# A change to a kernel

A Trainium2 kernel in Tile for eight cores. Each change is traced through the code before it is run; then its result is given, and at the end why.

## The inputs

From the reference program:

~~~python
D_MODEL = 2048
BATCH = 1
SEQ = 256
DEPTH = 1
CHUNK = 64
D_BRANCH = D_MODEL // 2
HEAD_DIM = 64
RWKV_HEADS = D_BRANCH // HEAD_DIM
ATTN_HEADS = D_BRANCH // HEAD_DIM
LORA_DECAY = 64
LORA_ICLR = 64
DECAY_SCALE = 0.606531
PAST_CHUNKS = 8
PAST = PAST_CHUNKS * CHUNK
BAND = (PAST_CHUNKS + 1) * CHUNK
REL_CLIP = 256
N_BRANCH = 2
NORM_EPS = 1e-6
GN_EPS = 64e-5
IN_SIZES = (D_BRANCH,) * 8 + (D_MODEL,) * 2
D_IN = sum(IN_SIZES)
kernel_name = "hybrid_rwkv7_chunkattn_gated_block"
_first_inputs = setup_float32
_narrow_inputs = setup_float32
~~~

The reference program's inputs, by name, type and shape, before any split over the cores:

~~~text
x: bfloat16 [1, 256, 2048]
pre_norm_g: bfloat16 [1, 2048]
post_norm_g: bfloat16 [1, 2048]
w_in: bfloat16 [1, 2048, 12288]
mu_rkv: bfloat16 [1, 3, 1024]
mu_wa: bfloat16 [1, 2, 2048]
w0: bfloat16 [1, 1024]
w1: bfloat16 [1, 2048, 64]
w2: bfloat16 [1, 64, 1024]
a0: bfloat16 [1, 1024]
a1: bfloat16 [1, 2048, 64]
a2: bfloat16 [1, 64, 1024]
k_k: bfloat16 [1, 1024]
k_a: bfloat16 [1, 1024]
r_k: bfloat16 [1, 16, 64]
ln_x_g: bfloat16 [1, 1024]
ln_x_b: bfloat16 [1, 1024]
rel_bias: bfloat16 [1, 16, 513]
w_branch_rwkv: bfloat16 [1, 1024, 2048]
w_branch_attn: bfloat16 [1, 1024, 2048]
b_merge: bfloat16 [1, 2, 2048]
w_out: bfloat16 [1, 2048, 2048]
~~~

## The kernel

This version passes the check below.

~~~python
from concourse import mybir
import concourse.bass as bass
BF = mybir.dt.bfloat16
F = mybir.dt.float32
A = mybir.AluOpType
AF = mybir.ActivationFunctionType
X = mybir.AxisListType.X
GROUPS = [list(range(8))]
DECAY = 0.606531
def input_shard_spec():
    a = ("core_a", "core_b", "hbm")
    return {
        "mu_rkv": (None, None, a),
        "w0": (None, a), "a0": (None, a), "k_k": (None, a), "k_a": (None, a),
        "ln_x_g": (None, a), "ln_x_b": (None, a),
        "w2": (None, None, a), "a2": (None, None, a),
        "r_k": (None, a, None), "rel_bias": (None, a, None),
        "w_branch_rwkv": (None, None, a), "w_branch_attn": (None, None, a),
        "b_merge": (None, None, a), "w_out": (None, None, a),
        "post_norm_g": (None, a),
    }
def kernel(tc, ins, outs):
    with tc.sbuf_pool(name="sb", bufs=1) as sb, tc.psum_pool(name="ps", bufs=1) as pp:
        with tc.manual_schedule(engines={mybir.EngineType.PE}):
            _body(tc, ins, outs, sb, pp)
def _body(tc, ins, outs, sb, pp):
    nc = tc.nc
    V, S, P, PE = nc.vector, nc.scalar, nc.gpsimd, nc.tensor
    out = outs[0]
    TAGS = {"w_r": "wr", "evr0": "wr", "w_k": "wk", "eva": "wk",
            "w_qa": "wqa", "evo0": "wqa", "w_ka": "wka", "evo1": "wka"}
    def T(shape, dt, name):
        return sb.tile(shape, dt, name=name, tag=TAGS.get(name, name))
    BUFS = {"c": 2, "pj": 2, "at": 1, "sc": 1, "inv": 2}
    def PS(tag, dt=F):
        return pp.tile([128, 512 if dt == F else 1024], dt, name=tag, tag=tag, bufs=BUFS[tag])
    def mm(o, l, r, start=True, stop=True, **k):
        PE.matmul(o, l, r, start=start, stop=stop, **k)
    gm = T([12, 512], BF, "gm")
    nc.scalar.dma_start(out=gm[0:4, :], in_=ins["pre_norm_g"][0].rearrange("(q c) -> q c", q=4))
    nc.scalar.dma_start(out=gm[4:12, :], in_=ins["mu_wa"][0].rearrange("b (q c) -> (b q) c", q=4))
    xv = ins["x"][0].rearrange("(t p) d -> p t d", p=128)
    xq = [T([128, 2, 512], BF, f"x{q}") for q in range(4)]
    w1a1 = T([128, 2, 16, 64], BF, "w1a1")
    def load_x(q):
        nc.sync.dma_start(out=xq[q][:], in_=xv[:, :, 512 * q:512 * q + 512])
    load_x(0)
    for b, n in enumerate(("w1", "a1")):
        nc.sync.dma_start(out=w1a1[:, b].rearrange("p (q i) c -> p q i c", q=4),
                          in_=ins[n][0].rearrange("(q p i) c -> p q i c", q=4, p=128))
    for q in (1, 2, 3):
        load_x(q)
    pid = nc.sync.partition_id()
    rows = T([32, 128], BF, "rows")
    w2a2 = T([128, 128], BF, "w2a2")
    tiny = [(w2a2[0:64, :], ins["w2"][0]), (w2a2[64:128, :], ins["a2"][0]), (rows[0:3, :], ins["mu_rkv"][0])]
    late = []
    for i, n in enumerate(["w0", "a0", "k_k", "k_a", "ln_x_g", "ln_x_b"]):
        (tiny if i < 3 else late).append((rows[3 + i:4 + i, :], ins[n][:, :]))
    late.append((rows[9:10, :], ins["r_k"].rearrange("o h n -> o (h n)")))
    late.append((rows[10:14, :], ins["b_merge"][0].rearrange("b (t p) -> (b t) p", p=128)))
    wv = ins["w_in"][0].rearrange("(q p i) c -> p q i c", q=4, p=128)
    wg = {}
    def load_w(name, j):
        wg[name] = T([128, 16, 128], BF, "w_" + name)
        for q in range(4):
            nc.sync.dma_start(out=wg[name][:, 4 * q:4 * q + 4], in_=wv[:, q, :, bass.ds(pid * 128 + j * 1024, 128)])
            if late and q % 2:
                for _ in range(2 if len(late) > 1 else 1):
                    o, i = late.pop(0)
                    nc.sync.dma_start(out=o, in_=i)
    load_w("k", 1)
    load_w("v", 2)
    load_w("r", 0)
    load_w("qa", 4)
    load_w("ka", 5)
    load_w("zr", 3)
    wb = {}
    def load_m(n, j):
        wg[n] = T([128, 16, 256], BF, "w_" + n)
        for q in range(4):
            nc.sync.dma_start(out=wg[n][:, 4 * q:4 * q + 4], in_=wv[:, q, :, bass.ds(pid * 256 + 8192 + j * 2048, 256)])
    def load_b(n, key):
        wb[n] = T([128, 8, 256], BF, "wb_" + n)
        nc.sync.dma_start(out=wb[n][:], in_=ins[key][0].rearrange("(r p) c -> p r c", p=128))
    bw = T([128, 2, 384], BF, "bw")
    rb = ins["rel_bias"]
    for h in range(2):
        rbv = rb[0, h:h + 1, 1:2]
        nc.sync.dma_start(out=bw[:, h, :], in_=bass.AP(rbv.tensor, rbv.offset, [[1, 128], [1, 384]]))
    load_w("va", 6)
    load_w("za", 7)
    load_m("ma", 1)
    load_b("a", "w_branch_attn")
    load_m("mr", 0)
    load_b("r", "w_branch_rwkv")
    wo = T([128, 16, 256], BF, "wo")
    nc.sync.dma_start(out=wo[:], in_=ins["w_out"][0].rearrange("(k p) c -> p k c", p=128))
    gpb = T([128, 256], BF, "gpb")
    gpv = ins["post_norm_g"]
    nc.sync.dma_start(out=gpb[:], in_=gpv[0:1, :].to_broadcast([128, 256]))
    ones = T([128, 128], BF, "ones")
    ident = T([128, 128], BF, "ident")
    V.memset(ones[:], 1.0)
    P.affine_select(ident[:], ones[:], [[-1, 128]], A.is_equal, 0.0, base=0, channel_multiplier=1)
    I32 = mybir.dt.int32
    ti, si, xi = (T([128, 64], I32, n) for n in ("ti", "si", "xi"))
    P.iota(ti[:], [[1, 64]], base=0, channel_multiplier=0)
    P.iota(si[:], [[0, 64]], base=0, channel_multiplier=1)
    V.tensor_scalar(si[:], si[:], 63, None, A.bitwise_and)
    V.tensor_tensor(xi[:], ti[:], si[:], A.bitwise_xor)
    tf, sf, xf = (T([128, 64], F, n) for n in ("tf", "sf", "xf"))
    for o_, i_ in ((tf, ti), (sf, si), (xf, xi)):
        V.tensor_copy(o_[:], i_[:])
    mskT = T([128, 2, 64], BF, "mskT")
    V.tensor_tensor(mskT[:, 0, :], tf[:], sf[:], A.is_gt)
    V.tensor_tensor(mskT[:, 1, :], tf[:], sf[:], A.is_ge)
    V.tensor_tensor(xf[:], xf[:], mskT[:, 0, :], A.mult)
    for o, i in tiny:
        P.dma_start(out=o, in_=i)
    onesb = T([128, 512], BF, "onesb")
    V.memset(onesb[:], 1.0)
    onesf = T([128, 128], F, "onesf")
    V.memset(onesf[:], 1.0)
    identf = T([128, 128], F, "identf")
    V.tensor_copy(identf[:], ident[:])
    neghalf = T([128, 2], F, "neghalf")
    V.memset(neghalf[:], -0.5)
    bones = T([128, 128], BF, "bones")
    V.memset(bones[:], 0.0)
    V.memset(bones[0:64, 0:64], 1.0)
    V.memset(bones[64:128, 64:128], 1.0)
    hsel = T([128, 2], BF, "hsel")
    V.memset(hsel[:], 0.0)
    V.memset(hsel[0:64, 0:1], 1.0)
    V.memset(hsel[64:128, 1:2], 1.0)
    zeros = T([128, 128], BF, "zeros")
    V.memset(zeros[:], 0.0)
    cmat = T([128, 128], BF, "cmat")
    V.scalar_tensor_tensor(cmat[:], bones[:], -1.0 / 64, ident[:], A.mult, A.add)
    identc2 = T([128, 2, 64], BF, "identc2")
    for i in range(2):
        V.tensor_tensor(identc2[:, i], ident[:, 0:64], ident[:, 64:128], A.add)
    lev = [1, 2, 4, 8, 16, 32]
    lm = {}
    rst = T([128, 4, 65], F, "rst")
    V.memset(rst[:], 1.0)
    V.memset(rst[:, :, 0:1], 0.0)
    hT = T([128, 16, 256], BF, "hT")
    g32 = T([128, 4, 4], F, "g32")
    muwa = T([128, 2, 4, 4], BF, "muwa")
    ssq = T([128, 2, 4], F, "ssq")
    junk = T([128, 512], BF, "junk")
    junka = T([128, 512], BF, "junka")
    wd = T([128, 2, 16, 64], BF, "wd")
    lba = T([128, 257], BF, "lba")
    V.memset(lba[:, 0:1], 0.0)
    E = mybir.EngineType
    warm = T([128, 2], BF, "warm")
    S.activation(warm[:], ones[:, 0:2], AF.Tanh)
    with tc.manual_schedule(engines={E.PE, E.Activation, E.DVE}):
        wps = PS("pj")
        for _ in range(7):
            mm(wps[:, 0:512], ones[:], onesb[:])
        gps = PS("c", BF)
        gpv = gps[:, 0:48].rearrange("p (i n) -> p i n", i=4)
        for i in range(4):
            PE.transpose(gpv[:, i, :], gm[0:12, i::4], ident[0:12, 0:12])
        V.tensor_copy(g32[:], gpv[:, :, 0:4].rearrange("p i q -> p q i"))
        V.tensor_copy(muwa[:], gpv[:, :, 4:12].rearrange("p i (b q) -> p b q i", b=2))
        mu16 = muwa[:].rearrange("p b q i -> p b (q i)")
        def turn(q):
            tps = PS("c", BF), PS("sc" if q % 2 else "at", BF)
            for i in range(4):
                tpv = tps[i // 2][:, 0:512].rearrange("p (k t) -> p k t", k=2)
                for j in range(2):
                    PE.transpose(tpv[:, i % 2, 128 * j:128 * j + 128], xq[q][:, j, i::4], ident[:])
            return [t[:, 0:512].rearrange("p (k t) -> p k t", k=2) for t in tps]
        def turn_s(q, tp):
            for i in range(2):
                S.activation(hT[:, 4 * q + i, :], tp[0][:, i, :], AF.Copy, scale=g32[:, q, i:i + 1])
        def turn_v(q, tp):
            V.tensor_tensor(hT[:, 4 * q + 2:4 * q + 4, :], tp[1], g32[:, q, 2:4].unsqueeze(2).to_broadcast([128, 2, 256]), A.mult)
        def stat(e, q, j):
            xs_ = xq[q][:, j, :]
            if e is S:
                S.activation(junka[:], xs_, AF.Square, accum_out=ssq[:, j, q:q + 1])
            else:
                V.scalar_tensor_tensor(junk[:], xs_, 1.0, xs_, A.mult, A.mult, accum_out=ssq[:, j, q:q + 1])
        lp1, lp0 = PS("inv"), PS("inv")
        def lora(l, w, q):
            for k in range(4 * q, 4 * q + 4):
                for b in range(2):
                    mm(l[64 * b:64 * b + 64, 0:256], w[:, b, k, :], hT[:, k, :], start=(k == 0), stop=(k == 15))
        def warm_up(n):
            for _ in range(n):
                mm(wps[:, 0:512], ones[:], onesb[:])
        t0 = turn(0)
        warm_up(2)
        stat(S, 0, 0)
        turn_s(0, t0)
        V.tensor_tensor(wd[:, 0], w1a1[:, 0], mu16[:, 0].unsqueeze(2).to_broadcast([128, 16, 64]), A.mult)
        P.tensor_tensor(wd[:, 1], w1a1[:, 1], mu16[:, 1].unsqueeze(2).to_broadcast([128, 16, 64]), A.mult)
        turn_v(0, t0)
        t1 = turn(1)
        stat(S, 0, 1)
        turn_s(1, t1)
        turn_v(1, t1)
        stat(V, 1, 0)
        stat(V, 1, 1)
        lora(lp0, w1a1, 0)
        t2 = turn(2)
        turn_s(2, t2)
        turn_v(2, t2)
        lora(lp1, wd, 0)
        t3 = turn(3)
        turn_s(3, t3)
        turn_v(3, t3)
        stat(V, 2, 0)
        stat(S, 2, 1)
        stat(V, 3, 0)
        stat(S, 3, 1)
        lora(lp0, w1a1, 1)
        lora(lp1, wd, 1)
        for q in (2, 3):
            lora(lp0, w1a1, q)
            lora(lp1, wd, q)
        rstd = T([128, 2], F, "rstd")
        V.tensor_reduce(rstd[:], ssq[:], X, A.add)
        V.tensor_scalar(rstd[:], rstd[:], 1.0 / 2048, 1e-6, A.mult, A.add)
        P.tensor_tensor(rstd[:], rstd[:], neghalf[:], A.pow)
        dg = T([128, 2, 128], F, "dg")
        for j in range(2):
            V.tensor_scalar(dg[:, j, :], identf[:], rstd[:, j:j + 1], None, A.mult)
    cb = {}
    for b in lev:
        cb[b] = T([128, 64], BF, f"cb{b}")
        P.tensor_scalar(cb[b][:], xf[:], float(b), None, A.is_ge)
    for b in lev:
        if b == 32:
            lm[b] = cb[b]
        else:
            lm[b] = T([128, 64], BF, f"lm{b}")
            P.tensor_tensor(lm[b][:], cb[b][:], cb[2 * b][:], A.subtract)
    rbc = T([128, 256], F, "rbc")
    def rbc_matmul():
        rps = PS("c")
        mm(rps[:, 0:256], onesf[:], dg[:].rearrange("p a b -> p (a b)"))
        S.activation(rbc[:], rps[:, 0:256], AF.Copy)
    queue = []
    def fill(n):
        while n > 0 and queue:
            try:
                n -= next(queue[0])
            except StopIteration:
                queue.pop(0)
    held = []
    def flush():
        while held:
            held.pop(0)()
    def drain():
        fill(1 << 20)
    def gproj(w, done, hold=False):
        ps = PS("pj")
        for k_ in range(16):
            mm(ps[:, 0:256], w[:, k_, :], hT[:, k_, :], start=(k_ == 0), stop=(k_ == 15))
            if k_ < 15:
                yield 1
        if hold:
            held.append(lambda: done(ps))
        else:
            done(ps)
        yield 1
    raws, shf = {}, {}
    for n in "kvr":
        raws[n] = T([128, 257], F, "raw_" + n)
        V.memset(raws[n][:, 0:1], 0.0)
    def raw(n, ps):
        idx = "rkv".index(n)
        V.tensor_tensor(raws[n][:, 1:257], ps[:, 0:256], rbc[:], A.mult)
        tmp = T([128, 256], F, "tmp_" + n)
        S.activation(tmp[:], raws[n][:, 1:257], AF.Copy, scale=vec2[:, idx:idx + 1])
        return tmp
    def mix(n, tmp):
        idx = "rkv".index(n)
        shf[n] = T([128, 256], BF, "t_" + n)
        V.scalar_tensor_tensor(shf[n][:], raws[n][:, 0:256], MU(idx), tmp[:], A.mult, A.add)
    def shifted(n):
        return gproj(wg[n], lambda ps: mix(n, raw(n, ps)), hold=True)
    pk = PS("pj")
    for k_ in range(8):
        mm(pk[:, 0:256], wg["k"][:, k_, :], hT[:, k_, :], start=(k_ == 0), stop=False)
    vps = PS("sc", BF)
    PE.transpose(vps[:, 0:14], rows[0:14, :], ident[0:14, 0:14])
    vec = T([128, 14], F, "vec")
    V.tensor_copy(vec[:], vps[:, 0:14])
    MU = lambda i: vec[:, i:i + 1]
    KK, KA, LG, LB = vec[:, 5:6], vec[:, 6:7], vec[:, 7:8], vec[:, 8:9]
    vec2 = T([128, 10], F, "vec2")
    V.tensor_scalar(vec2[:, 0:3], vec[:, 0:3], -1.0, 1.0, A.mult, A.add)
    V.tensor_scalar(vec2[:, 3:5], vec[:, 3:5], 0.5, None, A.mult)
    V.tensor_scalar(vec2[:, 5:6], KA, 0.5, None, A.mult)
    V.tensor_scalar(vec2[:, 6:7], KA, -0.5, 1.0, A.mult, A.add)
    bmh = T([128, 4], F, "bmh")
    V.tensor_scalar(bmh[:], vec[:, 10:14], 0.5, None, A.mult)
    rkones = T([128, 128], BF, "rkones")
    V.tensor_scalar(rkones[:], bones[:], vec[:, 9:10], None, A.mult)
    qT, kT = T([128, 256], BF, "qT"), T([128, 256], BF, "kT")
    va = T([128, 2, 128], BF, "va")
    ready = set()
    def need(n):
        while n not in ready:
            fill(1)
    def done_q(ps):
        V.scalar_tensor_tensor(qT[:], ps[:, 0:256], 0.125, rbc[:], A.mult, A.mult)
    def done_k(ps):
        V.tensor_tensor(kT[:], ps[:, 0:256], rbc[:], A.mult)
        ready.add("ka")
    def gva():
        for j in range(2):
            ps = PS("pj")
            for kb in range(16):
                mm(ps[:, 0:128], hT[:, kb, 128 * j:128 * j + 128], wg["va"][:, kb, :], start=(kb == 0), stop=(kb == 15))
                if kb < 15:
                    yield 0.5
            S.activation(va[:, j, :], ps[:, 0:128], AF.Copy, scale=rstd[:, j:j + 1])
            if j:
                ready.add("va")
            yield 0.5
    sil = {}
    def gsilu(n):
        def done(ps):
            zs = T([128, 256], F, "zs_" + n)
            V.tensor_tensor(zs[:], ps[:, 0:256], rbc[:], A.mult)
            th = T([128, 256], F, "th_" + n)
            S.activation(th[:], zs[:], AF.Tanh, scale=0.5)
            sil[n] = T([128, 256], F, "sl_" + n)
            V.scalar_tensor_tensor(sil[n][:], th[:], 1.0, zs[:], A.add, A.mult)
        return gproj(wg[n], done)
    tg = {n: T([128, 2, 256], F, "tg" + n) for n in ("ma", "mr")}
    hg = T([128, 2, 256], F, "hg")
    def ggate(n, j):
        bi, js = (0 if n == "mr" else 1), slice(128 * j, 128 * j + 128)
        ps = PS("pj")
        pv = ps[:, 0:256].rearrange("p (c t) -> p c t", c=2)
        for ct in range(2):
            for k_ in range(16):
                mm(pv[:, ct, :], wg[n][:, k_, 128 * ct:128 * ct + 128], hT[:, k_, js], start=(k_ == 0), stop=(k_ == 15))
                if (ct, k_) != (1, 15):
                    yield 0.5
        g = T([128, 2, 128], F, f"g{n}{j}")
        V.tensor_tensor(g[:], pv, rbc[:, js].unsqueeze(1).to_broadcast([128, 2, 128]), A.mult)
        for ct in range(2):
            S.activation(tg[n][:, ct, js], g[:, ct], AF.Tanh, scale=0.5, bias=bmh[:, 2 * bi + ct:2 * bi + ct + 1])
        if n == "mr":
            V.tensor_scalar(hg[:, :, js], tg[n][:, :, js], 0.5, 0.5, A.mult, A.add)
        yield 0.5
    queue += [shifted("v"), shifted("r"), gproj(wg["qa"], done_q), gproj(wg["ka"], done_k), gsilu("zr"), gva(),
              gsilu("za"), ggate("ma", 0), ggate("mr", 0), ggate("ma", 1), ggate("mr", 1)]
    HF = [slice(0, 64), slice(64, 128)]
    def prod(l, i, tag="c"):
        pvs = []
        for h in range(2):
            ps = PS(tag)
            pv = ps[:, 0:128].rearrange("p (j t) -> p j t", j=2)
            for j in range(2):
                for f in range(2):
                    cs = slice(128 * j + 64 * f, 128 * j + 64 * f + 64)
                    mm(pv[HF[f], j, :], l[HF[h], cs], AR[HF[h], i, cs])
            pvs.append(pv)
        return pvs
    def evac(j, o, i):
        if j:
            S.activation(o, i, AF.Copy)
        else:
            V.tensor_copy(o, i)
    with tc.manual_schedule(engines={E.PE, E.Activation, E.DVE}):
        rbc_matmul()
        for k_ in range(8, 16):
            mm(pk[:, 0:256], wg["k"][:, k_, :], hT[:, k_, :], start=False, stop=(k_ == 15))
        lt = T([128, 256], BF, "lt")
        V.tensor_tensor(lba[:, 1:257], lp1[:, 0:256], rbc[:], A.mult)
        V.tensor_tensor(lt[:], lp0[:, 0:256], rbc[:], A.mult)
        V.tensor_tensor(lt[:], lt[:], lba[:, 0:256], A.add)
        V.tensor_tensor(raws["k"][:, 1:257], pk[:, 0:256], rbc[:], A.mult)
        V.tensor_tensor(lt[:], lt[:], lba[:, 1:257], A.subtract)
        lsb = T([64, 256], BF, "lsb")
        S.activation(lsb[:], lt[0:64, :], AF.Tanh)
        l2 = PS("c"), PS("c")
        fill(13)
        mm(l2[0][:, 0:256], w2a2[0:64, :], lsb[:])
        mm(l2[1][:, 0:256], w2a2[64:128, :], lt[64:128, :])
        tw = T([128, 256], F, "tw")
        ta = T([128, 256], BF, "ta")
        S.activation(tw[:], l2[0][:, 0:256], AF.Tanh, scale=0.5, bias=vec2[:, 3:4])
        tmp_k = T([128, 256], F, "tmp_k")
        S.activation(tmp_k[:], raws["k"][:, 1:257], AF.Copy, scale=vec2[:, 1:2])
        S.activation(ta[:], l2[1][:, 0:256], AF.Tanh, scale=0.5, bias=vec2[:, 4:5])
        kkr, kf, k2, bb = (T([128, 256], BF, n) for n in ("kkr", "kf", "k2", "bb"))
        lw = T([128, 4, 65], F, "lw")
        V.memset(lw[:, :, 0:1], 0.0)
        V.tensor_scalar(lw[:, :, 1:65], tw[:].rearrange("p (c t) -> p c t", t=64), -DECAY / 2, -DECAY / 2, A.mult, A.add)
        L5 = T([128, 4, 65], F, "L5")
        fl = lambda t: t.rearrange("p c t -> p (c t)")
        V.tensor_tensor_scan(fl(L5[:]), fl(rst[:]), fl(lw[:]), 0.0, A.mult, A.add)
        mix("k", tmp_k)
        k = shf["k"]
        V.tensor_scalar(kkr[:], k[:], KK, None, A.mult)
        fill(9)
        c4 = lambda t: t.rearrange("p (c t) -> p c t", t=64)
        eP, eI, eV = (T([128, 256], BF, n) for n in ("eP", "eI", "eV"))
        PC = T([128, 4], F, "PC")
        S.activation(c4(eI[:]), L5[:, :, 1:65], AF.Exp, scale=-1.0)
        S.activation(c4(eV[:]), L5[:, :, 0:64], AF.Exp)
        sq = T([128, 256], BF, "sq")
        S.activation(sq[:], k[:], AF.Square, scale=KK)
        V.scalar_tensor_tensor(bb[:], ta[:], 1.0, kkr[:], A.add, A.mult)
        AR = T([128, 2, 256], BF, "AR")
        bt, kt, be, ke, rk = (T([128, 256], BF, n) for n in ("bt", "kt", "be", "ke", "rk"))
        V.tensor_tensor(AR[:, 0, :], kkr[:], eV[:], A.mult)
        V.tensor_tensor(bt[:], bb[:], eI[:], A.mult)
        fill(7)
        sps = PS("at")
        for j in range(2):
            mm(sps[:, 2 * j:2 * j + 2], sq[:, 128 * j:128 * j + 128], hsel[:])
        nn = T([128, 4], F, "nn")
        V.tensor_scalar(nn[:], sps[:, 0:4], 1e-24, -2.0, A.max, A.mult)
        V.reciprocal(nn[:], nn[:])
        fill(5)
        pvs = prod(bt, 0)
        LabT = T([128, 2, 2, 64], BF, "LabT")
        for j in range(2):
            for h in range(2):
                n1 = nn[:, 2 * j + h:2 * j + h + 1]
                if h:
                    S.activation(LabT[:, j, h, :], pvs[h][:, j, :], AF.Copy, scale=n1)
                else:
                    V.tensor_scalar(LabT[:, j, h, :], pvs[h][:, j, :], n1, None, A.mult)
        LT = {}
        lab4 = LabT[:].rearrange("p j h t -> p (j h) t")
        TT1 = T([128, 2, 2, 64], BF, "TT1")
        for b in lev:
            LT[b] = T([128, 2, 2, 64], BF, f"LT{b}")
        L4 = lambda b: LT[b][:].rearrange("p j h t -> p (j h) t")
        lmb = lambda b: lm[b][:].unsqueeze(1).to_broadcast([128, 4, 64])
        V.tensor_tensor(L4(1), lab4, lmb(1), A.mult)
        V.tensor_tensor(L4(2), lab4, lmb(2), A.mult)
        V.tensor_tensor(TT1[:].rearrange("p j h t -> p j (h t)"), LT[1][:].rearrange("p j h t -> p j (h t)"),
                        identc2[:].rearrange("p h t -> p (h t)").unsqueeze(1).to_broadcast([128, 2, 128]), A.add)
        P.tensor_tensor(L4(4), lab4, lmb(4), A.mult)
        def eye():
            xp = PS("inv"), PS("inv")
            for j in range(2):
                mm(xp[j][:, 0:128], ident[:], identc2[:].rearrange("p h t -> p (h t)"), stop=False)
            return xp
        h2 = lambda t: t.rearrange("p (h t) -> p h t", h=2)
        Tc, TTc = {}, {}
        W = T([128, 2, 2, 128], BF, "W")
        Vn, Kn, Bn = (T([128, 2, 128], BF, n) for n in ("Vn", "Kn", "Bn"))
        xp = eye()
        fill(12)
        for j in range(2):
            for h in range(2):
                for f in range(2):
                    mm(xp[j][HF[f], 64 * h:64 * h + 64], LT[1][HF[f], j, h, :], identc2[HF[f], 0, :], start=False, stop=(h == 1))
            Tc[j] = T([128, 2, 64], BF, f"T1_{j}")
            evac(j, Tc[j][:], h2(xp[j][:, 0:128]))
            TTc[j] = TT1[:, j]
    fill(3)
    S.activation(PC[:], L5[:, :, 64], AF.Exp)
    S.activation(c4(eP[:]), L5[:, :, 1:65], AF.Exp)
    flush()
    V.tensor_scalar(kf[:], ta[:], vec2[:, 5:6], vec2[:, 6:7], A.mult, A.add)
    V.tensor_tensor(k2[:], k[:], kf[:], A.mult)
    V.tensor_tensor(kt[:], k2[:], eI[:], A.mult)
    pcb = PC[:].unsqueeze(2).to_broadcast([128, 4, 64])
    P.tensor_tensor(c4(be[:]), c4(bt[:]), pcb, A.mult)
    P.tensor_tensor(L4(8), lab4, lmb(8), A.mult)
    P.tensor_tensor(c4(ke[:]), c4(kt[:]), pcb, A.mult)
    for b in (16, 32):
        P.tensor_tensor(L4(b), lab4, lmb(b), A.mult)
    dps = {}
    for c in (1, 2):
        dps[c] = T([128, 128], BF, f"dp{c}")
        P.tensor_scalar(dps[c][:], ident[:], PC[:, c:c + 1], None, A.mult)
    LakT, LrbT, LrkT = (T([128, 2, 2, 64], BF, n) for n in ("LakT", "LrbT", "LrkT"))
    ms = lambda i: mskT[:, i, :].unsqueeze(1).to_broadcast([128, 2, 64])
    def side_nat_a():
        v = shf["v"]
        tp = PS("c")
        for j in range(2):
            js = slice(128 * j, 128 * j + 128)
            mm(tp[:, 128 * j:128 * j + 128], v[:, js], cmat[:])
            mm(tp[:, 256 + 128 * j:384 + 128 * j], AR[:, 0, js], ident[:])
        S.activation(Vn[:].rearrange("p j d -> p (j d)"), tp[:, 0:256], AF.Copy)
        S.activation(W[:, :, :, 0:64], tp[:, 256:512].rearrange("p (j h d) -> p j h d", j=2, h=2), AF.Copy)
    def side_nat_b():
        tp = PS("c")
        for j in range(2):
            js = slice(128 * j, 128 * j + 128)
            mm(tp[:, 128 * j:128 * j + 128], ke[:, js], ident[:])
            mm(tp[:, 256 + 128 * j:384 + 128 * j], be[:, js], ident[:])
        S.activation(Kn[:].rearrange("p j d -> p (j d)"), tp[:, 0:256], AF.Copy)
        for j in range(2):
            for h in range(2):
                S.activation(Bn[:, j, HF[h]], tp[:, 256 + 128 * j + 64 * h:320 + 128 * j + 64 * h], AF.Copy, scale=nn[:, 2 * j + h:2 * j + h + 1])
    def side_lak():
        pvs = prod(kt, 0)
        for h in range(2):
            V.tensor_tensor(LakT[:, :, h, :], pvs[h], ms(0), A.mult)
    def side_lv():
        lv = PS("c")
        for j in range(2):
            for h in range(2):
                for f in range(2):
                    mm(lv[HF[f], 128 * j + 64 * h:128 * j + 64 * h + 64], LakT[HF[f], j, h, :], Vn[HF[f], j, HF[h]])
        S.activation(W[:, :, :, 64:128], lv[:, 0:256].rearrange("p (j h d) -> p j h d", j=2, h=2), AF.Copy)
    def side_r():
        while "r" not in shf:
            fill(1)
        flush()
        V.tensor_tensor(AR[:, 1, :], shf["r"][:], eP[:], A.mult)
        P.tensor_tensor(rk[:], shf["r"][:], k2[:], A.mult)
    def side_lrb():
        pvs = prod(bt, 1)
        for j in range(2):
            for h in range(2):
                V.scalar_tensor_tensor(LrbT[:, j, h, :], pvs[h][:, j, :], nn[:, 2 * j + h:2 * j + h + 1], mskT[:, 1, :], A.mult, A.mult)
    def side_lrk():
        pvs = prod(kt, 1)
        for h in range(2):
            V.tensor_tensor(LrkT[:, :, h, :], pvs[h], ms(1), A.mult)
    bv = T([128, 256], F, "bv")
    def side_bonus():
        bps = PS("at")
        mm(bps[:, 0:256], rkones[:], rk[:])
        V.tensor_tensor(bv[:], bps[:, 0:256], shf["v"][:], A.mult)
    gap = {(2, 0): (side_nat_a, 1), (2, 1): (side_r, 4), (4, 0): (side_lak, 1), (4, 1): (None, 4), (8, 0): (side_nat_b, 1), (8, 1): (side_lv, 2),
           (16, 0): (side_lrb, 1), (16, 1): (side_lrk, 2), (32, 0): (side_bonus, 2), (32, 1): (None, 4)}
    def between(b, i):
        f, n = gap.get((b, i), (None, 2))
        if f:
            f()
        fill(n)
    for b in lev[1:]:
        last = b == lev[-1]
        xs = {}
        xp = eye()
        for j in range(2):
            for h in range(2):
                for f in range(2):
                    mm(xp[j][HF[f], 64 * h:64 * h + 64], LT[b][HF[f], j, h, :], Tc[j][HF[f], h, :], start=False, stop=(h == 1))
            xs[j] = T([128, 2, 64], BF, f"X{b}_{j}")
            evac(j, xs[j][:], h2(xp[j][:, 0:128]))
        between(b, 0)
        for j in range(2):
            tps = PS("inv")
            if not last:
                for h in range(2):
                    for f in range(2):
                        mm(tps[HF[f], 64 * h:64 * h + 64], TTc[j][HF[f], h, :], xs[j][HF[f], h, :])
            for h in range(2):
                for f in range(2):
                    mm(tps[HF[f], 128 + 64 * h:192 + 64 * h], xs[j][HF[f], h, :], TTc[j][HF[f], h, :])
            if not last:
                Tc[j] = T([128, 2, 64], BF, f"Tn{b}_{j}")
                evac(j, Tc[j][:], h2(tps[:, 0:128]))
            tt = T([128, 2, 64], BF, f"TTn{b}_{j}")
            evac(j, tt[:], h2(tps[:, 128:256]))
            TTc[j] = tt[:]
        between(b, 1)
    PT = T([128, 2, 2, 256], BF, "PT")
    bias, prb = {}, {}
    for h in range(2):
        for j in range(2):
            n = 128 * (j + 1)
            bt_ = T([128, n], BF, f"bias{h}{j}")
            hi = 255 + 128 * j
            P.tensor_copy(bt_[:], bw[:, h, hi - n + 1:hi + 1][:, ::-1])
            P.memset(bt_[0:64, n - 64:n], -1e30)
            bias[h, j] = bt_
    def score(h, j, tag="at"):
        hs, n = HF[h], 128 * (j + 1)
        sp = PS(tag)
        mm(sp[:, 0:n], ident[:], bias[h, j][:], stop=False)
        mm(sp[:, 0:n], qT[hs, 128 * j:128 * j + 128], kT[hs, 0:n], start=False)
        mx = T([128, 1], F, f"mx{h}{j}")
        V.tensor_reduce(mx[:], sp[:, 0:n], X, A.max, negate=True)
        pr = T([128, n], BF, f"pr{h}{j}")
        rsum = T([128, 1], F, f"rsum{h}{j}")
        S.activation(pr[:], sp[:, 0:n], AF.Exp, bias=mx[:], accum_out=rsum[:])
        V.reciprocal(rsum[:], rsum[:])
        pn = T([128, n], BF, f"pn{h}{j}")
        V.tensor_scalar(pn[:], pr[:], rsum[:], None, A.mult)
        prb[h, j] = pn
    def flip(h, j):
        n = 128 * (j + 1)
        tp = PS("inv", BF)
        for kt_ in range(j + 1):
            PE.transpose(tp[:, 128 * kt_:128 * kt_ + 128], prb[h, j][:, 128 * kt_:128 * kt_ + 128], ident[:])
        evac(j, PT[:, h, 0:j + 1, 128 * j:128 * j + 128], tp[:, 0:n].rearrange("p (k q) -> p k q", q=128))
    need("ka")
    G, H, ZT = {}, {}, {}
    flat = lambda t: t.rearrange("p h d -> p (h d)")
    for j in range(2):
        ps = PS("inv")
        for h in range(2):
            for f in range(2):
                mm(ps[HF[f], 128 * h:128 * h + 128], TTc[j][HF[f], h, :], W[HF[f], j, h, :])
        gh = T([128, 2, 2, 64], BF, f"GH{j}")
        evac(j, gh[:].rearrange("p a h d -> p h a d"), ps[:, 0:256].rearrange("p (h a d) -> p h a d", h=2, a=2))
        G[j], H[j] = gh[:, 0], gh[:, 1]
    MT, St = {}, {}
    sa, sb_ = PS("c"), PS("c")
    sps_ = {0: sa[:, 0:128], 1: sb_[:, 0:128], 2: sa[:, 128:256]}
    def m_t(c):
        j, rs = c // 2, HF[c % 2]
        ps = PS("inv")
        mm(ps[:, 0:128], ident[:], dps[c][:], stop=False)
        mm(ps[:, 0:128], flat(G[j][rs]), Bn[rs, j, :], start=False)
        MT[c] = T([128, 128], BF, f"MT{c}")
        V.tensor_tensor(MT[c][:], ps[:, 0:128], bones[:], A.mult)
    def s_local(c):
        j, rs = c // 2, HF[c % 2]
        o = sps_[c]
        mm(o, Bn[rs, j, :], flat(H[j][rs]), stop=False)
        mm(o, Kn[rs, j, :], Vn[rs, j, :], start=False, stop=(c == 0))
    def s_step(c):
        o = sps_[c]
        if c > 0:
            mm(o, MT[c][:], St[c][:], start=False)
        St[c + 1] = T([128, 128], BF, f"St{c + 1}")
        V.tensor_tensor(St[c + 1][:], o, bones[:], A.mult)
    def z_t(c):
        j, f = c // 2, c % 2
        ZT[c] = T([128, 64], BF, f"ZT{c}")
        zp = PS("inv")
        mm(zp[:, 0:64], ident[:], AR[:, 1, 64 * c:64 * c + 64], stop=False)
        for h in range(2):
            mm(zp[HF[h], 0:64], G[j][HF[f], h, :], LrbT[HF[f], j, h, :], start=False, stop=True)
        S.activation(ZT[c][:], zp[:, 0:64], AF.Copy)
    yps = {}
    def y_local(j):
        yps[j] = PS("sc" if j else "at")[:, 0:128]
        mm(yps[j], zeros[:], ident[:], stop=False)
        for f in range(2):
            for h in range(2):
                o = yps[j][HF[f], HF[h]]
                mm(o, LrkT[HF[f], j, h, :], Vn[HF[f], j, HF[h]], start=False, stop=False)
                mm(o, LrbT[HF[f], j, h, :], H[j][HF[f], h, :], start=False, stop=(j == 0 and f == 0 and h == 1))
    def y_state(c):
        mm(yps[c // 2][HF[c % 2], 0:128], ZT[c][:], St[c][:], start=False)
    yns, evrs, gb = {}, {}, {}
    def norm(j):
        gss = T([128, 2], F, f"gss{j}")
        ysq = T([128, 2, 64], BF, f"ysq{j}")
        for h in range(2):
            S.activation(ysq[:, h, :], yps[j][:, HF[h]], AF.Square, scale=0.125, accum_out=gss[:, h:h + 1])
        V.tensor_scalar(gss[:], gss[:], 64e-5, None, A.add)
        P.tensor_tensor(gss[:], gss[:], neghalf[:], A.pow)
        yns[j] = T([128, 128], BF, f"yn{j}")
        for h in range(2):
            V.tensor_scalar(yns[j][:, HF[h]], yps[j][:, HF[h]], gss[:, h:h + 1], None, A.mult)
    def gates():
        while "zr" not in sil:
            fill(1)
        zr = sil["zr"]
        gs = T([128, 256], F, "gs")
        V.scalar_tensor_tensor(bv[:], bv[:], LB, zr[:], A.add, A.mult)
        V.tensor_scalar(gs[:], zr[:], LG, None, A.mult)
        gb["gs"] = gs
    def y_out(j):
        js = slice(128 * j, 128 * j + 128)
        ytp = PS("inv", BF)
        PE.transpose(ytp[:, 0:128], yns[j][:], ident[:])
        t1 = T([128, 128], F, f"t1{j}")
        V.tensor_tensor(t1[:], ytp[:, 0:128], gb["gs"][:, js], A.mult)
        yr = T([128, 128], BF, f"yr{j}")
        V.tensor_tensor(yr[:], t1[:], bv[:, js], A.add)
        evrs[j] = T([128, 8, 128], BF, f"evr{j}")
        _bcast(tc, evrs[j], yr[:], "R p t -> S p R t", f"r{j}")
    fill(3)
    s_local(0)
    s_step(0)
    m_t(1)
    s_local(1)
    score(0, 0, "sc")
    z_t(1)
    m_t(2)
    s_local(2)
    fill(2)
    s_step(1)
    y_local(0)
    y_state(1)
    norm(0)
    z_t(2)
    z_t(3)
    fill(2)
    s_step(2)
    y_local(1)
    y_state(2)
    fill(3)
    y_state(3)
    norm(1)
    gates()
    fill(2)
    score(0, 1)
    fill(3)
    y_out(0)
    flip(0, 0)
    score(1, 0, "sc")
    fill(5)
    y_out(1)
    flip(0, 1)
    score(1, 1)
    fill(8)
    flip(1, 0)
    fill(6)
    flip(1, 1)
    need("va")
    while "za" not in sil:
        fill(1)
    fill(4)
    za = sil["za"]
    op_ = PS("sc")
    for h in range(2):
        hs = HF[h]
        mm(op_[hs, 0:256], va[:, 0, hs], PT[:, h, 0, :], stop=False)
        mm(op_[hs, 128:256], va[:, 1, hs], PT[:, h, 1, 128:256], start=False)
    ya = T([128, 256], BF, "ya")
    V.scalar_tensor_tensor(ya[:], op_[:, 0:256], 0.5, za[:], A.mult, A.mult)
    eva = T([128, 8, 256], BF, "eva")
    _bcast(tc, eva, ya[:], "R p t -> S p R t", "a")
    ua = T([128, 2, 256], F, "ua")
    evms = {}
    def branch(n, ev, j):
        ps = PS("c")
        pv = ps[:, 0:256].rearrange("p (c t) -> p c t", c=2)
        for ct in range(2):
            for R in range(8):
                mm(pv[:, ct, :], wb[n][:, R, 128 * ct:128 * ct + 128], ev[:, R, :], start=(R == 0), stop=(R == 7))
        return pv
    tail = queue[-2:]
    del queue[-2:]
    for j in range(2):
        js = slice(128 * j, 128 * j + 128)
        drain()
        if j == 0:
            queue += tail
        V.scalar_tensor_tensor(ua[:, :, js], tg["ma"][:, :, js], 1.0, branch("a", eva[:, :, js], j), A.add, A.mult)
        ur = T([128, 2, 128], F, f"ur{j}")
        V.tensor_tensor(ur[:], branch("r", evrs[j], j), hg[:, :, js], A.mult)
        mg = T([128, 2, 128], BF, f"mg{j}")
        V.tensor_tensor(mg[:], ur[:], ua[:, :, js], A.add)
        evms[j] = T([128, 8, 2, 128], BF, f"evm{j}")
        _bcast(tc, evms[j], mg[:], "R p c t -> S p R c t", f"m{j}")
    for j in range(2):
        evm = evms[j]
        wps = PS("c")
        for _ in range(6):
            mm(wps[:, 0:256], ones[:], onesb[:, 0:256])
        om = T([128, 258], BF, f"om{j}")
        ps = PS("sc" if j else "at")
        for q in range(16):
            mm(ps[:, 0:256], evm[:, q // 2, q % 2, :], wo[:, q, :], start=(q == 0), stop=(q == 15))
        jk = T([128, 256], BF, f"jk{j}")
        sc = T([128, 1], F, f"sc{j}")
        S.activation(jk[:], ps[:, 0:256], AF.Square, scale=0.5, accum_out=sc[:])
        V.scalar_tensor_tensor(om[:, 0:256], ps[:, 0:256], 0.5, gpb[:], A.mult, A.mult)
        V.tensor_copy(om[:, 256:257], sc[:])
        V.tensor_tensor(om[:, 257:258], sc[:], om[:, 256:257], A.subtract)
        evo = T([128, 8, 258], BF, f"evo{j}")
        _bcast(tc, evo, om[:], "R p c -> S p R c", f"o{j}")
        tot = T([128, 1], F, f"tot{j}")
        V.tensor_reduce(tot[:], evo[:, :, 256:258], mybir.AxisListType.XY, A.add)
        V.tensor_scalar(tot[:], tot[:], 1.0 / 2048, 1e-6, A.mult, A.add)
        P.tensor_tensor(tot[:], tot[:], neghalf[:, 0:1], A.pow)
        for q in range(4):
            res = T([128, 2, 256], BF, f"res{j}{q}")
            if q % 2 == 0:
                V.tensor_scalar(res[:], evo[:, 2 * q:2 * q + 2, 0:256], tot[:], None, A.mult)
            else:
                S.activation(res[:], evo[:, 2 * q:2 * q + 2, 0:256], AF.Copy, scale=tot[:])
            fr = res[:].rearrange("p r c -> p (r c)")
            V.tensor_tensor(fr, fr, xq[q][:, j, :], A.add)
            (nc.sync if q % 2 == 0 else nc.scalar).dma_start(out=out[0, 128 * j:128 * j + 128, 512 * q:512 * q + 512], in_=fr)
def _bcast(tc, dst, src, pat, stream):
    with tc.collective(replica_groups=GROUPS, shared_outs=[dst[:]], sems=1, stream=stream) as cc:
        (s,) = cc.sems
        inc = cc.remote_dma_broadcast_einops(dst[:], src, remote_sem=s, repeat=pat)
        cc.wait_inc(s, inc, acquire=[dst[:]])
~~~

## The check

Each version is built for the chip and then run in the instruction-level simulator with its race detector on. The run must end, and the outputs must be finite and agree with the reference within bounds. A version can fail by a data race, a semaphore race, a deadlock, NaN or inf, wrong values, a read of memory that it has not written, or a refusal by the build. The simulator fills memory that was never written with NaN and refuses most reads of bytes that still belong to an earlier tile. Tile gives a tile its slot at its first write; tiles of one tag take their slots in the order in which the code first writes them, while other ready work may be reordered; a deadlock over slots is found when the kernel is built.

## Change 1, to the kernel above

~~~diff
--- before.py
+++ after.py
@@ -121,11 +121,14 @@
     onesb = T([128, 512], BF, "onesb")
     V.memset(onesb[:], 1.0)
     onesf = T([128, 128], F, "onesf")
-    V.memset(onesf[:], 1.0)
+    V.memset(onesf[:], 2048 ** 0.5)
     identf = T([128, 128], F, "identf")
     V.tensor_copy(identf[:], ident[:])
     neghalf = T([128, 2], F, "neghalf")
     V.memset(neghalf[:], -0.5)
+    ones16 = T([128, 16], F, "ones16")
+    V.memset(ones16[:], 1.0)
+    junkf = T([128, 16], F, "junkf")
     bones = T([128, 128], BF, "bones")
     V.memset(bones[:], 0.0)
     V.memset(bones[0:64, 0:64], 1.0)
@@ -226,8 +229,8 @@
             lora(lp0, w1a1, q)
             lora(lp1, wd, q)
         rstd = T([128, 2], F, "rstd")
-        V.tensor_reduce(rstd[:], ssq[:], X, A.add)
-        V.tensor_scalar(rstd[:], rstd[:], 1.0 / 2048, 1e-6, A.mult, A.add)
+        for j in range(2):
+            V.scalar_tensor_tensor(junkf[:, 0:4], ssq[:, j, :], 2048e-6 / 4, ones16[:, 0:4], A.add, A.mult, accum_out=rstd[:, j:j + 1])
         P.tensor_tensor(rstd[:], rstd[:], neghalf[:], A.pow)
         dg = T([128, 2, 128], F, "dg")
         for j in range(2):
@@ -419,7 +422,7 @@
         bt, kt, be, ke, rk = (T([128, 256], BF, n) for n in ("bt", "kt", "be", "ke", "rk"))
         V.tensor_tensor(AR[:, 0, :], kkr[:], eV[:], A.mult)
         V.tensor_tensor(bt[:], bb[:], eI[:], A.mult)
-        fill(7)
+        fill(13)
         sps = PS("at")
         for j in range(2):
             mm(sps[:, 2 * j:2 * j + 2], sq[:, 128 * j:128 * j + 128], hsel[:])
@@ -503,7 +506,7 @@
         S.activation(Kn[:].rearrange("p j d -> p (j d)"), tp[:, 0:256], AF.Copy)
         for j in range(2):
             for h in range(2):
-                S.activation(Bn[:, j, HF[h]], tp[:, 256 + 128 * j + 64 * h:320 + 128 * j + 64 * h], AF.Copy, scale=nn[:, 2 * j + h:2 * j + h + 1])
+                V.tensor_scalar(Bn[:, j, HF[h]], tp[:, 256 + 128 * j + 64 * h:320 + 128 * j + 64 * h], nn[:, 2 * j + h:2 * j + h + 1], None, A.mult)
     def side_lak():
         pvs = prod(kt, 0)
         for h in range(2):
@@ -535,8 +538,8 @@
         bps = PS("at")
         mm(bps[:, 0:256], rkones[:], rk[:])
         V.tensor_tensor(bv[:], bps[:, 0:256], shf["v"][:], A.mult)
-    gap = {(2, 0): (side_nat_a, 1), (2, 1): (side_r, 4), (4, 0): (side_lak, 1), (4, 1): (None, 4), (8, 0): (side_nat_b, 1), (8, 1): (side_lv, 2),
-           (16, 0): (side_lrb, 1), (16, 1): (side_lrk, 2), (32, 0): (side_bonus, 2), (32, 1): (None, 4)}
+    gap = {(2, 0): (side_nat_a, 1), (2, 1): (side_r, 4), (4, 0): (side_lak, 1), (4, 1): (None, 4), (8, 0): (side_nat_b, 1), (8, 1): (side_lv, 4),
+           (16, 0): (side_lrb, 1), (16, 1): (side_lrk, 4), (32, 0): (side_bonus, 2), (32, 1): (None, 4)}
     def between(b, i):
         f, n = gap.get((b, i), (None, 2))
         if f:
@@ -708,6 +711,7 @@
     fill(3)
     y_out(0)
     flip(0, 0)
+    fill(8)
     score(1, 0, "sc")
     fill(5)
     y_out(1)
@@ -728,60 +732,75 @@
         mm(op_[hs, 0:256], va[:, 0, hs], PT[:, h, 0, :], stop=False)
         mm(op_[hs, 128:256], va[:, 1, hs], PT[:, h, 1, 128:256], start=False)
     ya = T([128, 256], BF, "ya")
-    V.scalar_tensor_tensor(ya[:], op_[:, 0:256], 0.5, za[:], A.mult, A.mult)
+    V.scalar_tensor_tensor(ya[:], op_[:, 0:256], 0.5 * 2048 ** 0.5, za[:], A.mult, A.mult)
     eva = T([128, 8, 256], BF, "eva")
     _bcast(tc, eva, ya[:], "R p t -> S p R t", "a")
-    ua = T([128, 2, 256], F, "ua")
+    ua = T([128, 2, 2, 128], F, "ua")
     evms = {}
-    def branch(n, ev, j):
-        ps = PS("c")
-        pv = ps[:, 0:256].rearrange("p (c t) -> p c t", c=2)
+    def branch(pv, n, ev, ct):
+        for R in range(8):
+            mm(pv, wb[n][:, R, 128 * ct:128 * ct + 128], ev[:, R, :], start=(R == 0), stop=(R == 7))
+    def branch_a(j):
+        js = slice(128 * j, 128 * j + 128)
+        pa = PS("c")
+        pv = pa[:, 0:256].rearrange("p (c t) -> p c t", c=2)
         for ct in range(2):
-            for R in range(8):
-                mm(pv[:, ct, :], wb[n][:, R, 128 * ct:128 * ct + 128], ev[:, R, :], start=(R == 0), stop=(R == 7))
-        return pv
+            branch(pv[:, ct, :], "a", eva[:, :, js], ct)
+        V.scalar_tensor_tensor(ua[:, j], tg["ma"][:, :, js], 1.0, pv, A.add, A.mult)
+    def branch_r(j, c0, c1):
+        js = slice(128 * j, 128 * j + 128)
+        pr_ = PS("at" if c0 else "sc")
+        pv = pr_[:, 0:256].rearrange("p (c t) -> p c t", c=2)
+        for ct in range(c0, c1):
+            branch(pv[:, ct, :], "r", evrs[j], ct)
+        ur = T([128, c1 - c0, 128], F, f"ur{j}{c0}")
+        V.tensor_tensor(ur[:], pv[:, c0:c1, :], hg[:, c0:c1, js], A.mult)
+        mg = T([128, c1 - c0, 128], BF, f"mg{j}{c0}")
+        V.tensor_tensor(mg[:], ur[:], ua[:, j, c0:c1], A.add)
+        evm = T([128, 8, c1 - c0, 128], BF, f"evm{j}{c0}")
+        _bcast(tc, evm, mg[:], "R p c t -> S p R c t", f"m{j}{c0}")
+        for ct in range(c0, c1):
+            evms[j, ct] = evm[:, :, ct - c0, :]
     tail = queue[-2:]
     del queue[-2:]
+    drain()
+    queue += tail
+    branch_a(0)
+    branch_r(0, 0, 2)
+    drain()
+    branch_a(1)
+    branch_r(1, 0, 1)
+    branch_r(1, 1, 2)
+    wov = wo[:].rearrange("p (r c) n -> p c r n", c=2)
     for j in range(2):
-        js = slice(128 * j, 128 * j + 128)
-        drain()
-        if j == 0:
-            queue += tail
-        V.scalar_tensor_tensor(ua[:, :, js], tg["ma"][:, :, js], 1.0, branch("a", eva[:, :, js], j), A.add, A.mult)
-        ur = T([128, 2, 128], F, f"ur{j}")
-        V.tensor_tensor(ur[:], branch("r", evrs[j], j), hg[:, :, js], A.mult)
-        mg = T([128, 2, 128], BF, f"mg{j}")
-        V.tensor_tensor(mg[:], ur[:], ua[:, :, js], A.add)
-        evms[j] = T([128, 8, 2, 128], BF, f"evm{j}")
-        _bcast(tc, evms[j], mg[:], "R p c t -> S p R c t", f"m{j}")
-    for j in range(2):
-        evm = evms[j]
-        wps = PS("c")
-        for _ in range(6):
-            mm(wps[:, 0:256], ones[:], onesb[:, 0:256])
-        om = T([128, 258], BF, f"om{j}")
-        ps = PS("sc" if j else "at")
-        for q in range(16):
-            mm(ps[:, 0:256], evm[:, q // 2, q % 2, :], wo[:, q, :], start=(q == 0), stop=(q == 15))
-        jk = T([128, 256], BF, f"jk{j}")
-        sc = T([128, 1], F, f"sc{j}")
-        S.activation(jk[:], ps[:, 0:256], AF.Square, scale=0.5, accum_out=sc[:])
-        V.scalar_tensor_tensor(om[:, 0:256], ps[:, 0:256], 0.5, gpb[:], A.mult, A.mult)
-        V.tensor_copy(om[:, 256:257], sc[:])
-        V.tensor_tensor(om[:, 257:258], sc[:], om[:, 256:257], A.subtract)
-        evo = T([128, 8, 258], BF, f"evo{j}")
-        _bcast(tc, evo, om[:], "R p c -> S p R c", f"o{j}")
+        om = T([128, 2, 130], BF, f"om{j}")
+        pss = PS("inv"), PS("inv")
+        for ct in range(2):
+            if j:
+                wps = PS("c")
+                for _ in range(3):
+                    mm(wps[:, 0:256], ones[:], onesb[:, 0:256])
+            for ab in range(2):
+                for R in range(8):
+                    mm(pss[ab][:, 0:128], evms[j, ct][:, R, :], wov[:, ct, R, 128 * ab:128 * ab + 128],
+                       start=(ct == 0 and R == 0), stop=(ct == 1 and R == 7))
+        evo = T([128, 8, 2, 130], BF, f"evo{j}")
+        jk = T([128, 2, 128], BF, f"jk{j}")
+        for ab in range(2):
+            S.activation(jk[:, ab], pss[ab][:, 0:128], AF.Square, scale=0.5, accum_out=om[:, ab, 128:130].bitcast(F))
+            V.scalar_tensor_tensor(om[:, ab, 0:128], pss[ab][:, 0:128], 0.5 * 2048 ** 0.5, gpb[:, 128 * ab:128 * ab + 128], A.mult, A.mult)
+        _bcast(tc, evo, om[:], "R p a c -> S p R a c", f"o{j}")
         tot = T([128, 1], F, f"tot{j}")
-        V.tensor_reduce(tot[:], evo[:, :, 256:258], mybir.AxisListType.XY, A.add)
-        V.tensor_scalar(tot[:], tot[:], 1.0 / 2048, 1e-6, A.mult, A.add)
+        V.scalar_tensor_tensor(junkf[:].rearrange("p (r a) -> p r a", r=8), evo[:, :, :, 128:130].bitcast(F).rearrange("p r a o -> p r (a o)"),
+                               2048e-6 / 16, ones16[:].rearrange("p (r a) -> p r a", r=8), A.add, A.mult, accum_out=tot[:])
         P.tensor_tensor(tot[:], tot[:], neghalf[:, 0:1], A.pow)
         for q in range(4):
-            res = T([128, 2, 256], BF, f"res{j}{q}")
+            res = T([128, 2, 2, 128], BF, f"res{j}{q}")
             if q % 2 == 0:
-                V.tensor_scalar(res[:], evo[:, 2 * q:2 * q + 2, 0:256], tot[:], None, A.mult)
+                V.tensor_scalar(res[:], evo[:, 2 * q:2 * q + 2, :, 0:128], tot[:], None, A.mult)
             else:
-                S.activation(res[:], evo[:, 2 * q:2 * q + 2, 0:256], AF.Copy, scale=tot[:])
-            fr = res[:].rearrange("p r c -> p (r c)")
+                S.activation(res[:], evo[:, 2 * q:2 * q + 2, :, 0:128], AF.Copy, scale=tot[:])
+            fr = res[:].rearrange("p r a c -> p (r a c)")
             V.tensor_tensor(fr, fr, xq[q][:, j, :], A.add)
             (nc.sync if q % 2 == 0 else nc.scalar).dma_start(out=out[0, 128 * j:128 * j + 128, 512 * q:512 * q + 512], in_=fr)
 def _bcast(tc, dst, src, pat, stream):
~~~

### Trace

1. Hunks in order.
 - Hunk 1: `onesf` holds 2048**0.5; new `ones16` and `junkf`, each [128,16] F, 64 bytes per partition.
 - Hunk 2: `rstd` is produced by two `scalar_tensor_tensor` with `accum_out`, instead of reduce plus affine.
 - Hunk 3: `fill(7)` becomes `fill(13)` inside the PE/Activation/DVE block; this moves the tag `pj` (2 slots).
 - Hunk 4: the `Bn` evacuation moves from ACT to DVE.
 - Hunk 5: gap counts (8,1) and (16,1) go from 2 to 4.
 - Hunk 6: a `fill(8)` before `score(1, 0, "sc")`.
 - Hunk 7: the tail is rewritten: the scale in `ya`, `ua` layout, `branch_a`/`branch_r` on tags c, sc and at, `evm` split as 00, 10, 11, output matmul in two halves on `inv`, fp32 sums carried inside bf16 `om`/`evo`.

2. Does the scale of `rstd` agree at every user? The accumulator gives the sum of (ssq + 2048e-6/4) * 1 over 4 values, so ssq_total + 2048e-6. After the power -0.5 this is the old value divided by sqrt(2048). The accumulator adds, as `stat` shows: its two operators are both mult and its result is a sum of squares. Users are `dg` and `gva`. `dg` meets `onesf` = 45.2548 in `rbc_matmul`, so `rbc` is the old value. `onesf` has no other reader. `va` is smaller by sqrt(2048), and `0.5 * 2048 ** 0.5` in `ya` restores it. The softmax between is independent of `va`. The values match.

3. Are the operands of that new instruction legal and written? `ssq[:, j, :]` and `ones16[:, 0:4]` are both SBUF, [128,4], from partition 0, so the quadrant rule for two SBUF inputs is kept. `ones16` is set by its memset; `junkf` is only ever an output. Both columns of `rstd` are written before Pool reads them, and Tile supplies the wait.

4. Hunk 3, slots of `pj`. The order is `wps` slot 0, `pk` slot 1, v slot 0, r slot 1, qa slot 0, ka slot 1. Each projection is 16 units: v 1-16, r 17-32, qa 33-48, ka 49-64. Old running totals: 13, 22, 29, 34, 46, 49. New: 13, 22, 35, 40, 52, 55. v and r are `hold=True`, and `held` is flushed only after the block. Question: does qa's first matmul (unit 33), queued on PE before the `sps` matmuls, wait for a read of v's bank that cannot come?
 The reader is `raw("v", ps)` on DVE, traced after the block. In the old totals unit 33 already fell in `fill(5)`, ahead of `prod(bt, 0)` and so ahead of the DVE `LabT` writes. That version could only finish if DVE work traced after the block may run ahead of the block's own. Here that same freedom is needed one place earlier, before `nn`. `raw`'s first instruction needs only `rbc`, the bank and the memset of `raws`, none of which depends on `nn`.

5. New in step 4's totals: unit 48 and units 49-52 now fall in `fill(12)`. `done_q` becomes a DVE instruction of the block, and ka's first matmul needs r's bank, read by `raw("r", ps)`, or qa's, read by `done_q`, before the `LT[1]` matmuls and `Tc` evacuations. `raw("r")` needs only r's bank (complete at unit 32) and `rbc`. `done_q` needs qa complete, which needs v's bank free. No chain returns to a `Tc` evacuation. By the freedom established in step 4 this is no cycle; how the builder ranks such instructions is not printed, so a residue of doubt stays.

6. Is `shf["r"]` still present for `side_r`? Both held items are flushed after `fill(3)`, so the `while` does not turn. Gap fills now total 26, so the count is 81 after the level loop; ka ended at 64 and zr at 80. Later fills 3, 2, 2, 3, 2, 3, 8, 5, 8, 6 give 123; va ended at 96, za at 112, then `fill(4)` gives 127. ma0 runs over 113-128, so `queue` is [ma0, mr0, ma1, mr1], and `tail = queue[-2:]` takes ma1 and mr1 as named.

7. Hunk 4: `V.tensor_scalar` takes one PSUM input, a [128,1] scalar from SBUF and a bf16 SBUF output. That is allowed; the PSUM page of the Trainium skill limits VectorE to one PSUM tensor input. `Kn` on ACT reads the same bank; Tile serialises two engines on one bank.

8. Tail order. The first `drain()` finishes ma0 and mr0, so `tg["ma"]` and `hg` columns 0:128 exist for `branch_a(0)` and `branch_r(0, 0, 2)`. The tail is appended and the second `drain()` fills columns 128:256 before `branch_a(1)`. `ua[:, j]` is [128,2,128], and `ua[:, j, c0:c1]` matches `mg`.

9. PSUM tags of the branches. `branch_r(0,0,2)` takes sc after `op_`, whose last reader is `ya`. `branch_r(1,0,1)` takes sc after `ur00`. `branch_r(1,1,2)` takes at after `score(1,1)` and reads only `pv[:, 1:2, :]`, the columns it writes. In a two-group bank, ct=0 ends before ct=1's start clears bits, so no open sum is lost.

10. Output matmul, j=0: two `inv` tiles, one bank each. For each ab the start is at (ct 0, R 0) and the stop at (ct 1, R 7), 16 matmuls. The warm-up in j=1 writes a `c` bank only, so the open groups are safe. Weights: old index q pairs `evm[:, q//2, q%2]` with `wo[:, q]`, so q = 2R+ct; `"p (r c) n -> p c r n"` with c=2 gives `wov[:, ct, R]` = row block 2R+ct. `evms[1,1]` is `evm11[:, :, 0, :]`, index ct-c0 = 0. These agree.

11. Bytes of `om`: [128,2,130] bf16, the fp32 slot at 256 and at 516 within the row, both multiples of 4. ACT writes 128:130 and DVE 0:128, so all 130 are written before the broadcast. In `evo` the strides are 260 and 130 bf16 elements, 130 and 65 in fp32, so the bitcast divides evenly. `(a o)` merges an o of size 1, a single step of 65. Whether the printed builder's `rearrange` and `bitcast` take this cannot be settled from these lines.

12. Could the low half of an fp32, carried in a bf16 transfer, look like NaN? About one low half in 256 has all exponent bits set. The transfer is a copy with the same dtype at both ends, so bits pass unchanged, and the only arithmetic reader uses `.bitcast(F)`. `res` reads only `0:128`. This closes unless the simulator inspects DMA payloads by dtype, which no printed line states.

13. Final scale: `tot` = sum of 16 (s + 2048e-6/16), to the power -0.5, and `om` carries 0.5 * sqrt(2048). The old expression is the same product. `(r a c)` gives column 256r + 128a + c, the right output column.

14. Space and streams: `evo` grows from 4128 to 4160 bytes and `om` from 516 to 520, plus 128 bytes of constants; growth is at most a few hundred bytes, small beside the large tiles. Broadcasts go from seven streams to eight, each with its own semaphore, issued alike on every core. `evm10` and `evm11` are separate tiles.

15. Weighing. No certain fault was met. The riskiest new access is the fp32 sum inside bf16 `om`, closed by the read `evo[:, :, :, 128:130].bitcast(F)`. Next come a builder objection to that view and ka's early need for r's or qa's bank. The forecast is a pass.

Verdict before the run: it passes the check (chance of passing: 75 in 100).

### Result

The version produced NaN or inf.

~~~text
concourse.bass_interp.WorkerFailure: Worker process crashed during simulation: 1 (exit code 1), 3 (exit code 1), 6 (exit code 1)
Worker 1 raised bass_rust.NonfiniteError: om0_1488 has 1 nan elements, 0.0030048076923076925%
(The other workers' errors are in this exception's `raised`, and on stderr.)
~~~

## Trying a fix

Step 12 found it: 1 of the 128 * 260 = 33280 bf16 elements is 0.0030048 percent, so all of `om0` was inspected by its dtype. The payload needs a dtype safe for sums and pairs: fp32 tiles with bf16 views. Only worker 1's error is printed.

~~~diff
--- before.py
+++ after.py
@@ -774,5 +774,5 @@
     wov = wo[:].rearrange("p (r c) n -> p c r n", c=2)
     for j in range(2):
-        om = T([128, 2, 130], BF, f"om{j}")
+        om = T([128, 2, 65], F, f"om{j}")
         pss = PS("inv"), PS("inv")
         for ct in range(2):
@@ -785,12 +785,12 @@
                     mm(pss[ab][:, 0:128], evms[j, ct][:, R, :], wov[:, ct, R, 128 * ab:128 * ab + 128],
                        start=(ct == 0 and R == 0), stop=(ct == 1 and R == 7))
-        evo = T([128, 8, 2, 130], BF, f"evo{j}")
+        evo = T([128, 8, 2, 65], F, f"evo{j}")
         jk = T([128, 2, 128], BF, f"jk{j}")
         for ab in range(2):
-            S.activation(jk[:, ab], pss[ab][:, 0:128], AF.Square, scale=0.5, accum_out=om[:, ab, 128:130].bitcast(F))
-            V.scalar_tensor_tensor(om[:, ab, 0:128], pss[ab][:, 0:128], 0.5 * 2048 ** 0.5, gpb[:, 128 * ab:128 * ab + 128], A.mult, A.mult)
+            S.activation(jk[:, ab], pss[ab][:, 0:128], AF.Square, scale=0.5, accum_out=om[:, ab, 64:65])
+            V.scalar_tensor_tensor(om[:, ab, 0:64].bitcast(BF), pss[ab][:, 0:128], 0.5 * 2048 ** 0.5, gpb[:, 128 * ab:128 * ab + 128], A.mult, A.mult)
         _bcast(tc, evo, om[:], "R p a c -> S p R a c", f"o{j}")
         tot = T([128, 1], F, f"tot{j}")
-        V.scalar_tensor_tensor(junkf[:].rearrange("p (r a) -> p r a", r=8), evo[:, :, :, 128:130].bitcast(F).rearrange("p r a o -> p r (a o)"),
+        V.scalar_tensor_tensor(junkf[:].rearrange("p (r a) -> p r a", r=8), evo[:, :, :, 64:65].rearrange("p r a o -> p r (a o)"),
                                2048e-6 / 16, ones16[:].rearrange("p (r a) -> p r a", r=8), A.add, A.mult, accum_out=tot[:])
         P.tensor_tensor(tot[:], tot[:], neghalf[:, 0:1], A.pow)
@@ -798,7 +798,7 @@
             res = T([128, 2, 2, 128], BF, f"res{j}{q}")
             if q % 2 == 0:
-                V.tensor_scalar(res[:], evo[:, 2 * q:2 * q + 2, :, 0:128], tot[:], None, A.mult)
+                V.tensor_scalar(res[:], evo[:, 2 * q:2 * q + 2, :, 0:64].bitcast(BF), tot[:], None, A.mult)
             else:
-                S.activation(res[:], evo[:, 2 * q:2 * q + 2, :, 0:128], AF.Copy, scale=tot[:])
+                S.activation(res[:], evo[:, 2 * q:2 * q + 2, :, 0:64].bitcast(BF), AF.Copy, scale=tot[:])
             fr = res[:].rearrange("p r a c -> p (r a c)")
             V.tensor_tensor(fr, fr, xq[q][:, j, :], A.add)
~~~

Read as fp32, a pair of finite bf16 values takes its exponent from the high half and stays finite; the sum is an ordinary fp32. Rows keep 520 bytes in `om` and 4160 in `evo`, so space, offsets and values do not move. The new risk is the builder's handling of a view from fp32 down to bf16 over strided dims, the reverse of the view that already built. A later fault may have been hidden, but the trace found none. Chance of passing: 84 in 100.

The patched version passed the check.

The run confirms that the fp32 payload and the bf16 views of it build and pass; the patched version was not run on a chip. The broadcast moves the same bytes as before, so the patch only quiets the typed check. It gives up nothing of the change: no added order, copy or byte. Sending the sum as two real bf16 numbers, as the first kernel did, is another mend. No hunk was tested alone.

## Why change 1 failed

The deciding rule, that values are tested for finiteness under the dtype of the access, copies included, comes from the message: the one line that reads `om` is `_bcast(tc, evo, om[:], ...)`, and it read bf16. Before the change, the sum went as two real bf16 numbers, `om[:, 256:257]` and a residual, so no raw fp32 half stood under that dtype.

On a chip only the checker objects: the DMA page of the Trainium skill calls the default operation a memcpy, and the sum is read only through `.bitcast(F)`.

The trace in hindsight. Step 12 had the fault in hand: "About one low half in 256 has all exponent bits set." It then closed it with "so bits pass unchanged", "unless the simulator inspects DMA payloads by dtype". That assumed a typed finiteness test would not reach a copy's source, although the check lists NaN or inf as a failure of its own.

The count was left unfinished. With 128 × 2 = 256 low halves per tile, two tiles per core and eight cores, about 16 NaN patterns were to be expected, so under such a test failure was almost certain. Step 15 then ranked this access as closed by the final `.bitcast(F)` read, which says nothing of the broadcast's bf16 read.

The other recounts hold: 26 gap units, 81, 123 and 127 in step 6; 4160 and 520 bytes and eight streams in step 14. Step 11's doubt about the views from bf16 to fp32 is answered by the failing run, which reached simulation with them.

To carry over. When a change packs raw fp32 bits into a bf16 tile, check every access that still names the tile as bf16, copies included, and multiply the 1 in 256 NaN chance by the number of low halves; under a checker that tests values by dtype, an fp32 tile with bf16 views of its finite data avoids the report.
